# A change to a kernel

A Trainium2 kernel in Tile for eight cores. Each change is traced through the code before it is run; then its result is given, and at the end why.

## The inputs

From the reference program:

~~~python
D_MODEL = 1024
BATCH = 1
SEQ = 1024
DEPTH = 2
GRID_W = 64
CTX_LEN = 256
N_HEADS = 8
N_KV_HEADS = 2
HEAD_DIM = 64
GROUP = N_HEADS // N_KV_HEADS
ATTN_W = N_HEADS * HEAD_DIM
KV_W = N_KV_HEADS * HEAD_DIM
SHORT_W = 512
SHORT_K = 3
CONF_W = 512
CONF_K = 31
N_BRANCH = 3
Q_BLOCK = 128
ROPE_THETA = 10000.0
RMS_EPS = 1e-6
LN_EPS = 1e-5
SPLIT_SIZES = (ATTN_W, KV_W, KV_W, ATTN_W,
               SHORT_W, SHORT_W, SHORT_W, SHORT_W,
               CONF_W, CONF_W, CONF_W,
               N_BRANCH * D_MODEL)
D_IN = sum(SPLIT_SIZES)
K_LO = ATTN_W
V_HI = ATTN_W + 2 * KV_W
kernel_name = "hybrid_gqa_shortconv_conformer_dit_block"
_drawn_inputs = setup_float32
def setup_float32(seed: int = 0) -> dict:
    key = jax.random.key(0)
    ks = jax.random.split(key, 24)
    f32 = jnp.float32
    beta = (8.0 * DEPTH) ** -0.25
    def nrm(k, shape, scale):
        return jax.random.normal(k, shape, f32) * scale
    return {
        "x": nrm(ks[0], (BATCH, SEQ, D_MODEL), 1.0),
        "c": nrm(ks[1], (BATCH, D_MODEL), 1.0),
        "ctx": nrm(ks[2], (BATCH, CTX_LEN, D_MODEL), 1.0),
        "c_ctx": nrm(ks[3], (D_MODEL,), 1.0),
        "w_mod": nrm(ks[4], (DEPTH, D_MODEL, 3 * D_MODEL), D_MODEL ** -0.5),
        "b_mod": nrm(ks[5], (DEPTH, 3 * D_MODEL), 0.02),
        "w_in": nrm(ks[6], (DEPTH, D_MODEL, D_IN), D_MODEL ** -0.5),
        "q_gain": 1.0 + nrm(ks[7], (DEPTH, HEAD_DIM), 0.02),
        "k_gain": 1.0 + nrm(ks[8], (DEPTH, HEAD_DIM), 0.02),
        "w_proj_attn": nrm(ks[9], (DEPTH, ATTN_W, D_MODEL), beta * ATTN_W ** -0.5),
        "w_short_conv": nrm(ks[10], (DEPTH, SHORT_K, SHORT_W), SHORT_K ** -0.5),
        "w_proj_short": nrm(ks[11], (DEPTH, SHORT_W, D_MODEL), beta * SHORT_W ** -0.5),
        "w_conf_dw": nrm(ks[12], (DEPTH, CONF_K, CONF_W), CONF_K ** -0.5),
        "b_conf_dw": nrm(ks[13], (DEPTH, CONF_W), 0.02),
        "conf_ln_g": 1.0 + nrm(ks[14], (DEPTH, CONF_W), 0.02),
        "conf_ln_b": nrm(ks[15], (DEPTH, CONF_W), 0.02),
        "w_proj_conf": nrm(ks[16], (DEPTH, CONF_W, D_MODEL), beta * CONF_W ** -0.5),
        "b_proj_conf": nrm(ks[17], (DEPTH, D_MODEL), 0.02),
        "w_out": nrm(ks[18], (DEPTH, D_MODEL, D_MODEL), beta * D_MODEL ** -0.5),
        "post_ln_g": 1.0 + nrm(ks[19], (DEPTH, D_MODEL), 0.02),
        "post_ln_b": nrm(ks[20], (DEPTH, D_MODEL), 0.02),
    }
def setup_float32(seed=0):
    import zlib
    import numpy as np
    out = dict(_drawn_inputs(seed))
    spreads = {}
    factors = {'ctx': 8.0,
     'c_ctx': 6.027,
     'b_mod': 6.147,
     'q_gain': 8.0,
     'k_gain': 8.0,
     'b_conf_dw': 8.0,
     'conf_ln_g': 58.661,
     'conf_ln_b': 53.441,
     'b_proj_conf': 35.364}
    for name, (base, spread) in spreads.items():
        noise = np.random.default_rng([zlib.crc32(name.encode()), seed]).standard_normal(out[name].shape)
        drawn = base * np.exp(spread * noise) if base else spread * noise
        out[name] = __import__('jax').numpy.asarray(drawn.astype(out[name].dtype))
    for name, factor in factors.items():
        out[name] = (out[name] * factor).astype(out[name].dtype)
    return out
def setup_inputs():
    return {k: jnp.asarray(v).astype(jnp.bfloat16) for k, v in setup_float32(0).items()}
~~~

## The kernel

This version passes the check below. Parts that the changes do not touch are left out, as marked.

~~~python
import numpy as np
import ml_dtypes
import concourse.bass as bass
from concourse import mybir
from concourse.replica_groups import get_dma_mask_from_physical, logical_to_physical_core_id
from concourse.libnrt import PhysicalAddress
BF = mybir.dt.bfloat16
F32 = mybir.dt.float32
I32 = mybir.dt.int32
AF = mybir.ActivationFunctionType
OP = mybir.AluOpType
AX = mybir.AxisListType
GROUPS = [list(range(8))]
ALPHA = (2.0 * 2) ** 0.25
O_Q, O_KV, O_ZA, O_SB, O_SC, O_SH, O_ZS, O_CA, O_CG, O_ZC, O_G = (
    0, 512, 768, 1280, 1792, 2304, 2816, 3328, 3840, 4352, 4864)
KA, KVV, KC, KVC, KL, KW = 0, 256, 386, 450, 482, 546
def input_shard_spec():
    r = ("core_a", "core_b", "hbm")
    return {
        "x": (None, r, None),
        "ctx": (None, r, None),
        "w_mod": (None, None, r),
        "b_mod": (None, r),
    }
C_ID, C_PERM, C_1, C_MK, C_BLK, C_M32, C_N = 0, 128, 256, 259, 263, 265, 297
def _consts():
    p = np.arange(128)
# ... lines 29 to 31 left out
    for i in range(3):
        c[:, C_1 + i] = 1.0 / (512 << i)
    for i in range(4):
        c[i, C_MK + i] = -1.0
        c[64 + i, C_MK + i] = -1.0
    c[p, C_BLK + p // 64] = 0.5 / 64
    c[p, C_M32 + p % 32] = 1.0
    return c.astype(ml_dtypes.bfloat16)
def _rope():
    n = np.arange(1024)
    fr = 10000.0 ** (-np.arange(16) / 16.0)
    tab = np.zeros((8, 128, 256), np.float32)
    for f in range(128):
        d = f % 64
        pos = (n // 64) if d < 32 else (n % 64)
        ang = pos * fr[d % 16]
        sgn = -1.0 if (d % 32) < 16 else 1.0
        tab[:, f, 0:128] = np.cos(ang).reshape(8, 128)
        tab[:, f, 128:256] = (sgn * np.sin(ang)).reshape(8, 128)
    return tab
def kernel(tc, ins, outs):
    nc = tc.nc
    V, S, G, PE = nc.vector, nc.scalar, nc.gpsimd, nc.tensor
# ... lines 55 to 61 left out
    with st:
        P1 = st.enter_context(tc.sbuf_pool(name="persist", bufs=1))
        W2 = st.enter_context(tc.sbuf_pool(name="work2", bufs=2))
        WP = st.enter_context(tc.sbuf_pool(name="weights", bufs=1))
        PP = st.enter_context(tc.psum_pool(name="pproj", bufs=3))
        PS = st.enter_context(tc.psum_pool(name="patt", bufs=3))
        PO = st.enter_context(tc.psum_pool(name="pacc", bufs=2))
        RING = 12 * 8192
        ring = [0, 0]
        def wtile(shape):
            n = 2 * int(np.prod(shape[1:]))
            off = ring[1] if ring[1] + n <= RING else 0
            ring[0] += 1
            ring[1] = off + n
            i = ring[0]
            return WP.tile(shape, BF, name=f"w{i}", tag=f"w{i}", offset=off)
        chain = []
        mods = []
        def wdma(out_, in_, depth=3):
            h = out_.shape[1] // 2
            for a in (0, h):
                d = nc.sync.dma_start(out=out_[:, a:a + h], in_=in_[:, a:a + h])
                if len(chain) == 5:
                    tc.add_manual_dep(d.ins, mods[0].ins.name, mybir.DependencyInfo(mybir.DependencyClass.Sync, mybir.DependencyReason.DATA), reason="modulation first")
                if len(chain) >= depth:
                    tc.add_manual_dep(d.ins, chain[-depth].ins.name, mybir.DependencyInfo(mybir.DependencyClass.Sync, mybir.DependencyReason.DATA), reason="queue depth")
                chain.append(d)
        def pproj(dt=F32, n=512):
            return PP.tile([128, n], dt, name="pp", tag="pp")
        st.enter_context(tc.manual_schedule(engines={mybir.EngineType.PE}))
        c_rows = P1.tile([16, 128], BF, name="c_rows")
        b_rows = P1.tile([6, 128], BF, name="b_rows")
        nc.sync.dma_start(out=c_rows[0:8, :], in_=ins["c"][0].rearrange("(k p) -> k p", p=128))
        cst = P1.tile([128, C_N], BF, name="cst")
# ... lines 96 to 98 left out
        x_nat = P1.tile([128, 1024], BF, name="x_nat", tag="tA")
        ctx_nat = P1.tile([32, 1024], BF, name="ctx_nat", tag="tB")
# ... lines 101 to 106 left out
        prm = P1.tile([100, 128], BF, name="prm")
        row = 0
        R = {}
# ... lines 110 to 113 left out
        rope = P1.tile([128, 256], F32, name="rope")
        dwr = []
        for l in range(2):
            t = P1.tile([128, 128], BF, name=f"dwr{l}")
            V.memset(t[:], 0.0)
            dwr.append(t)
        def load_params_a():
            nc.sync.dma_start(out=rope[:], in_=rope_d[bass.ds(pid_s, 1)].squeeze(0))
        def load_params_b():
            row = 4
            for nm, n in (("w_short_conv", 24), ("b_conf_dw", 8), ("conf_ln_g", 8), ("conf_ln_b", 8),
                          ("b_proj_conf", 16), ("post_ln_g", 16), ("post_ln_b", 16)):
                src = ins[nm]
                src = src.rearrange("l k (c p) -> (l k c) p", p=128) if nm == "w_short_conv" else \
                    src.rearrange("l (c p) -> (l c) p", p=128)
                G.dma_start(out=prm[row:row + n, :], in_=src)
                R[nm] = row
                row += n
        def load_dwr(l):
            w = ins["w_conf_dw"][l]
            for j in range(4):
                nm_ = 8 if j < 3 else 7
                nc.sync.dma_start(out=dwr[l][0:16 * nm_, 32 * j:32 * j + 32],
                                  in_=w[bass.ds(j, nm_, 4), :].rearrange("m (a i) -> m a i", i=32))
        def wchunk_cols(l, col, n):
            t = wtile([128, 8, n])
            wdma(t[:, :, 0:n], ins["w_in"][l].rearrange("(k p) n -> p k n", p=128)[:, :, col:col + n])
            return t
        pc = pproj(BF, 1024)
        pw0 = PS.tile([128, 512], F32, name="pw", tag="ps")
        def heat0(n):
            for _ in range(n):
                PE.matmul(pw0[:, 0:256], ident, cst[:, 0:256], start=True, stop=True, skip_group_check=True)
        heat0(5)
        PE.transpose(pc[:, 0:16], c_rows[0:16, :], ident[0:16, 0:16])
        cth = P1.tile([128, 16], F32, name="cth")
        S.activation(cth[:], pc[:, 0:16], AF.Tanh, scale=0.5)
        csi0 = P1.tile([128, 16], F32, name="csi0")
        V.scalar_tensor_tensor(csi0[:], cth[:], 1.0, pc[:, 0:16], OP.add, OP.mult)
        csk = P1.tile([128, 8, 4], BF, name="csk")
# ... lines 154 to 157 left out
        bmT = P1.tile([128, 6], F32, name="bmT")
        modc = [P1.tile([128, 24, 2], F32, name=f"modc{l}") for l in range(2)]
        def mod_layer(l, wm):
# ... lines 161 to 169 left out
            snd = P1.tile([128, 3, 2], F32, name=f"mod_tx{l}")
# ... lines 171 to 173 left out
            with tc.collective(replica_groups=GROUPS, shared_outs=[dst], sems=1, stream="mod") as cc:
                (rs,) = cc.sems
                inc = cc.remote_dma_broadcast_einops(dst, snd[:].rearrange("p c v -> p (c v)"), remote_sem=rs, repeat="R p c -> S p R c")
                cc.wait_inc(rs, inc, acquire=[dst])
        def mod_cols(l):
            V.tensor_scalar(modc[l][:, 8:16, :], modc[l][:, 8:16, :], 1.0, None, OP.add)
            V.tensor_scalar(modc[l][:, 16:24, :], modc[l][:, 16:24, :], 0.5, None, OP.mult)
# ... lines 181 to 183 left out
        xT = P1.tile([128, 8, 160], BF, name="xT", tag="xT")
        axT = P1.tile([128, 8, 160], BF, name="axT")
# ... lines 186 to 198 left out
        prT = P1.tile([128, 100], F32, name="prT")
        shT = P1.tile([128, 24], BF, name="shT")
        hcb = P1.tile([128, 8], F32, name="hcb")
        hcg = P1.tile([128, 8], F32, name="hcg")
        def params_a():
            pd = pproj(BF, 1024)
            PE.transpose(pd[:, 0:4], prm[0:4, :], ident[0:4, 0:4])
            V.tensor_copy(prT[:, 0:4], pd[:, 0:4])
        def params_b():
            pd = pproj(BF, 1024)
            PE.transpose(pd[:, 0:100], prm[:], ident[0:100, 0:100])
            V.tensor_copy(prT[:, 4:100], pd[:, 4:100])
            a = R["w_short_conv"]
            V.tensor_scalar(shT[:], pd[:, a:a + 24], 0.5, None, OP.mult)
            V.tensor_scalar(hcb[:], prT[:, R["conf_ln_b"]:R["conf_ln_b"] + 8], 0.5, None, OP.mult)
            V.tensor_scalar(hcg[:], prT[:, R["conf_ln_g"]:R["conf_ln_g"] + 8], 0.5, None, OP.mult)
        params_a()
        mkf = P1.tile([128, 4], F32, name="mkf")
        V.tensor_copy(mkf[:], cst[:, C_MK:C_MK + 4])
        permf = P1.tile([128, 128], F32, name="permf")
        V.tensor_copy(permf[:], perm)
        qa = [P1.tile([128, 4, 160], BF, name=f"qa{g}") for g in range(2)]
        kvs = P1.tile([128, KW], BF, name="kvs")
        kvrx = P1.tile([128, 8, KW], BF, name="kvrx")
        vc = P1.tile([128, 2, 130], BF, name="vc")
# ... lines 224 to 232 left out
        hrx = P1.tile([128, 10, 256], BF, name="hrx")
        V.memset(hrx[:, 0, :], 0.0)
        V.memset(hrx[:, 9, :], 0.0)
        hs = P1.tile([128, 4, 64], BF, name="hs")
        V.memset(hs[:], 0.0)
        hp = P1.tile([128, 4, 224], BF, name="hp")
        V.memset(hp[:], 0.0)
        sp = P1.tile([128, 4, 164], BF, name="sp")
        load_params_b()
        def pcol(nm, l, i=0, n=None):
            nn = {"b_proj_conf": 8, "post_ln_g": 8, "post_ln_b": 8, "q_gain": 1, "k_gain": 1}.get(nm, 4)
            c0 = R[nm] + l * nn + i
            return prT[:, c0:c0 + (n or 1)]
        u = P1.tile([128, 8, 160], BF, name="u")
        ulo = P1.tile([128, 8, 32], BF, name="ulo")
        ah1 = P1.tile([128, 8, 128], BF, name="ah1")
        def warm(n, rhs, lhsT=None):
            pw = PS.tile([128, 512], F32, name="pw", tag="ps")
            w = int(np.prod(rhs.shape[1:]))
            o = pw[:, 0:w] if len(rhs.shape) == 2 else pw[:, 0:w].rearrange("p (a b) -> p a b", a=rhs.shape[1])
            for _ in range(n):
                PE.matmul(o, ident if lhsT is None else lhsT, rhs, start=True, stop=True, skip_group_check=True)
        def rsqrt(h, n, dsts, between=lambda: None):
            y = W2.tile([128, n], F32, name="nw_y", tag=f"nwy{n}")
            t = W2.tile([128, n], F32, name="nw_t", tag=f"nwt{n}")
            V.tensor_scalar(y[:].bitcast(I32), h.bitcast(I32), -0.5, float(0x5F3759DF - (1 << 22)), OP.mult, OP.add)
            between()
            for it in range(2):
                if n <= 2:
                    for c in range(n):
                        V.scalar_tensor_tensor(t[:, c:c + 1], y[:, c:c + 1], y[:, c:c + 1], h[:, c:c + 1], OP.mult, OP.mult)
                else:
                    V.tensor_tensor(t[:], y[:], y[:], OP.mult)
                    V.tensor_tensor(t[:], t[:], h, OP.mult)
                between()
                if it == 0:
                    V.scalar_tensor_tensor(y[:], t[:], 1.5, y[:], OP.subtract, OP.mult)
                else:
                    for d_ in dsts:
                        V.scalar_tensor_tensor(d_, t[:], 1.5, y[:], OP.subtract, OP.mult)
        def ln_cols(zt, zq, nk, ones, cx, heat=None):
            n = 2 if cx else 1
            nt = 160 if cx else 128
            pst = pproj()
            if heat:
                warm(heat[0], zq[:, 2:4, :])
            for a, src, on in ((0, zt, ones[0]), (n, zq, ones[1])):
                for c in range(n):
                    for k in range(nk):
                        PE.matmul(pst[:, a + c:a + c + 1], src[:, k, 32 * c:32 * c + 128], on, start=(k == 0), stop=(k == nk - 1))
            if heat:
                warm(heat[1], zq[:, 6:8, :])
            mn = W2.tile([128, n], F32, name="lnm", tag=f"lnm{n}")
            V.tensor_copy(mn[:], pst[:, 0:n])
            x = W2.tile([128, n], F32, name="lnx", tag=f"lnx{n}")
            V.scalar_tensor_tensor(x[:], mn[:], 0.5, mn[:], OP.mult, OP.mult)
            V.scalar_tensor_tensor(x[:], pst[:, n:2 * n], 0.5e-5, x[:], OP.add, OP.subtract)
            yb = W2.tile([128, 2, n], BF, name="lnyb", tag=f"lnyb{n}")
            rsqrt(x[:], n, [yb[:, 0, :]])
            V.tensor_tensor(yb[:, 1, :], mn[:], yb[:, 0, :], OP.mult)
            if heat:
                ab = ln_bcast(yb, n, nt)
                warm(heat[2], zq[:, 4:6, :], yb[:, 0, 0:1].to_broadcast([128, 128]))
                return lambda: ab
            return lambda: ln_bcast(yb, n, nt)
        def ln_bcast(yb, n, nt):
            pb = pproj()
            for i in range(2):
                for c in range(n):
                    PE.matmul(pb[:, nt * i + 128 * c:nt * i + 128 * c + (32 if c else 128)], yb[:, i, c:c + 1].to_broadcast([128, 128]),
                              ident[:, 96:128] if c else ident, start=True, stop=True)
            ab = W2.tile([128, 2, 160], BF, name="lnab", tag="lnab")
            S.activation(ab[:, :, 0:nt], pb[:, 0:2 * nt].rearrange("p (i n) -> p i n", n=nt), AF.Copy)
            return ab
        def make_D(l):
            pd = pproj(BF, 1024)
            PE.transpose(pd[:, 0:128], dwr[l][:], ident)
            wd = P1.tile([128, 128], BF, name="wd", tag="wd")
            V.tensor_scalar(wd[:], pd[:, 0:128], 0.5, None, OP.mult)
            D = P1.tile([128, 128, 32], BF, name="D", tag="D")
            mk = cst[:, C_M32:C_M32 + 32].unsqueeze(1)
            for i in range(4):
                G.tensor_tensor(D[:, 32 * i:32 * i + 32, :], wd[:, 32 * i:32 * i + 32].unsqueeze(2).to_broadcast([128, 32, 32]),
                                mk.to_broadcast([128, 32, 32]), OP.mult)
            return D
        def make_sg(l):
            sg = P1.tile([128, 12, 128], BF, name="sg", tag="sg")
            src = shT[:, 12 * l:12 * l + 12]
            G.affine_select(out=sg[:], in_=src.unsqueeze(2).to_broadcast([128, 12, 128]),
                            pattern=[[0, 12], [-1, 128]], compare_op=OP.is_equal, fill=0.0, base=0, channel_multiplier=1)
            return sg
        heat0(8)
        mod_cols(0)
        uc32 = P1.tile([128, 8, 32], F32, name="uc32")
# ... lines 327 to 336 left out
        def layer(l):
# ... lines 338 to 345 left out
            def mm(ps, w, n):
                for k in range(8):
                    PE.matmul(ps, w(k), u[:, k, 0:n], start=(k == 0), stop=(k == 7))
            def proj(w, cols, n):
                ps = pproj()
                v = ps[:, 0:len(cols) * n].rearrange("p (c n) -> p c n", n=n)
                for i, c in enumerate(cols):
                    mm(v[:, i, :], (lambda k: w[:, k, 128 * c:128 * c + 128]), n)
                return v
            def norm_stat(pv, n, cx):
                nn = 160 if cx else 128
                sq = W2.tile([128, 4, 160], BF, name="sq", tag="sq", bufs=1)
                S.activation(sq[:, 0:n, 0:nn], pv, AF.Square)
                nc_ = 4 * n if cx else 2 * n
                pss = PO.tile([128, 512], F32, name="pss", tag="po")
                for j in range(n):
                    PE.matmul(pss[:, 2 * j:2 * j + 2], sq[:, j, 0:128], blk2, start=True, stop=True)
                    if cx:
                        PE.matmul(pss[:, 2 * n + 2 * j:2 * n + 2 * j + 2], sq[:, j, 32:160], blk2, start=True, stop=True)
                x = W2.tile([128, 16], F32, name="ssx", tag="ssxc")
                V.tensor_scalar(x[:, 0:nc_], pss[:, 0:nc_], 0.5e-6, None, OP.add)
                y = W2.tile([128, 16], F32, name="ssy", tag="ssy")
                yhl = W2.tile([128, 2, 16], BF, name="yhl", tag="yhl")
                rsqrt(x[:, 0:nc_], nc_, [yhl[:, 0, 0:nc_], y[:, 0:nc_]])
                V.tensor_tensor(yhl[:, 1, 0:nc_], y[:, 0:nc_], yhl[:, 0, 0:nc_], OP.subtract)
                return yhl
            def norm_rope(pv, n, j0, ntot, yhl, cx, gain, sink):
                nn = 160 if cx else 128
                py = PO.tile([128, 512], F32, name="py", tag="po")
                yv = py[:, 0:n * nn].rearrange("p (c n) -> p c n", n=nn)
                for i in range(n):
                    for hl in range(2):
                        for c in range(2 if cx else 1):
                            for g in range(2):
                                col = 2 * ntot * c + 2 * (j0 + i) + g
                                PE.matmul(yv[64 * g:64 * g + 64, i, 128 * c:128 * c + (32 if c else 128)], yhl[:, hl, col:col + 1].to_broadcast([128, 64]),
                                          ident[:, 96:128] if c else ident, start=(hl == 0 and c == 0), stop=(hl == 1), skip_group_check=True)
                qdt = F32 if l == 0 else BF
                qn = W2.tile([128, n, nn], qdt, name="qn", tag="qn")
                V.scalar_tensor_tensor(qn[:], pv, gain, yv, OP.mult, OP.mult)
                return lambda: rope_stage(qn, n, ntot, sink)
            def rope_stage(qn, n, ntot, sink):
                pr = PO.tile([128, 512], F32, name="pr", tag="po")
                prv = pr[:, 0:n * 128].rearrange("p (c n) -> p c n", n=128)
                PE.matmul(prv, permf[:] if l == 0 else perm, qn[:, :, 0:128], start=True, stop=True)
                t1 = W2.tile([128, n, 128], F32, name="rt1", tag="rt", bufs=3)
                cosb = rope[:, 0:128].unsqueeze(1).to_broadcast([128, n, 128])
                sinb = rope[:, 128:256].unsqueeze(1).to_broadcast([128, n, 128])
                (V if ntot == 1 else G).tensor_tensor(t1[:], qn[:, :, 0:128], cosb, OP.mult)
                t2 = W2.tile([128, n, 128], F32, name="rt2", tag="rt", bufs=3)
                V.tensor_tensor(t2[:], prv, sinb, OP.mult)
                sink(t1, t2, qn)
# ... lines 398 to 414 left out
            def ksink(t1, t2, qn):
                V.tensor_tensor(kvs[0:64, 0:128], t1[0:64, 0, :], t2[0:64, 0, :], OP.add)
                V.tensor_tensor(kvs[64:128, 128:256], t1[64:128, 0, :], t2[64:128, 0, :], OP.add)
                for g in range(2):
                    b = slice(64 * g, 64 * g + 64)
                    V.tensor_copy(kvs[b, KC + 32 * g:KC + 32 * g + 32], qn[b, 0, 128:160])
                    if l == 0:
                        V.tensor_tensor(kvs[b, KL + 32 * g:KL + 32 * g + 32], qn[b, 0, 128:160], kvs[b, KC + 32 * g:KC + 32 * g + 32], OP.subtract)
            qraw = P1.tile([128, 4, 160], F32, name="qraw")
            def q_proj(h):
                ps = pproj()
                v = ps[:, 0:2 * nt].rearrange("p (c n) -> p c n", n=nt)
                for i in range(2):
                    j = 2 * h + i
                    for k in range(8):
                        for g in range(2):
                            PE.matmul(v[64 * g:64 * g + 64, i, :], w_q[:, k, 256 * g + 64 * j:256 * g + 64 * j + 64], u[:, k, 0:nt], start=(k == 0), stop=(k == 7))
                qe = S.activation(qraw[:, 2 * h:2 * h + 2, 0:nt], v, AF.Copy)
            def qsink(j0):
                def f(t1, t2, qn):
                    jj = slice(j0, j0 + 2)
                    V.tensor_tensor(qa[0][0:64, jj, 0:128], t1[0:64], t2[0:64], OP.add)
                    G.tensor_tensor(qa[1][64:128, jj, 0:128], t1[64:128], t2[64:128], OP.add)
                    if l == 0:
                        V.tensor_copy(qa[0][0:64, jj, 128:160], qn[0:64, :, 128:160])
                        G.tensor_copy(qa[1][64:128, jj, 128:160], qn[64:128, :, 128:160])
                return f
            kraw = P1.tile([128, 1, 160], F32, name="kraw")
# ... lines 443 to 451 left out
            def conf_g(h):
                pg = proj(w_cg, [2 * h, 2 * h + 1], nt)
                tg = W2.tile([128, 2, 160], BF, name="tg", tag="ev", bufs=3)
                te = S.activation(tg[:, :, 0:nt], pg, AF.Tanh, scale=0.5)
                tgs[h] = tg
                if l == 0 and h == 1:
                    ax = S.activation(axT[:], xT[:], AF.Copy, scale=ALPHA)
                    tc.add_manual_dep(ax.ins, te.ins.name, mybir.DependencyInfo(mybir.DependencyClass.Sync, mybir.DependencyReason.DATA), reason="not needed yet")
            def conf_a(h):
                tg = tgs[h]
                pa = proj(w_ca, [2 * h, 2 * h + 1], nt)
                V.scalar_tensor_tensor(hp[:, 2 * h:2 * h + 2, 15:143], tg[:, :, 0:128], 1.0, pa[:, :, 0:128], OP.add, OP.mult)
                if l == 0:
                    V.scalar_tensor_tensor(hp[:, 2 * h:2 * h + 2, 173:205], tg[:, :, 128:160], 1.0, pa[:, :, 128:160], OP.add, OP.mult)
# ... lines 466 to 486 left out
            W = {}
            def short_a(h):
                if h == 0:
                    W["sc"] = wchunk_cols(l, O_SC, 512)
                pg = proj(W["sc"], [2 * h, 2 * h + 1], nt)
                tg = W2.tile([128, 2, 160], BF, name="tg2", tag="tg2")
                S.activation(tg[:, :, 0:nt], pg, AF.Copy)
                W["tg", h] = tg
            def short_b(h):
                if h == 0:
                    W["sh"] = wchunk_cols(l, O_SH, 512)
                pa = proj(W["sh"], [2 * h, 2 * h + 1], nt)
                tg = W["tg", h]
                V.tensor_tensor(sp[:, 2 * h:2 * h + 2, 1:129], tg[:, :, 0:128], pa[:, :, 0:128], OP.mult)
                if l == 0:
                    V.tensor_tensor(sp[:, 2 * h:2 * h + 2, 131:163], tg[:, :, 128:160], pa[:, :, 128:160], OP.mult)
# ... lines 503 to 521 left out
            gt = P1.tile([128, 24, 160], BF, name="gt", tag="gt")
            def gate_unit(q, h):
                if h == 0:
                    W["g", q] = wchunk_cols(l, O_G + 512 * q, 512)
                pg = proj(W["g", q], [2 * h, 2 * h + 1], nt)
                S.activation(gt[:, 4 * q + 2 * h:4 * q + 2 * h + 2, 0:nt], pg, AF.Tanh, scale=0.5)
            def silu_unit(col, name, h):
                if h == 0:
                    W[name] = wchunk_cols(l, col, 512)
                    W[name + "t"] = P1.tile([128, 4, 160], BF, name=name, tag=name)
                t = W[name + "t"]
                pz = proj(W[name], [2 * h, 2 * h + 1], nt)
                th = W2.tile([128, 2, 160], BF, name="th", tag="ev", bufs=3)
                S.activation(th[:, :, 0:nt], pz, AF.Tanh, scale=0.5)
                V.scalar_tensor_tensor(t[:, 2 * h:2 * h + 2, 0:nt], th[:, :, 0:nt], 1.0, pz, OP.add, OP.mult)
            nv = 190 if l == 0 else 128
            hw = nv + 28
            H = [P1.tile([128, 4, 218], BF, name=f"H{q}") for q in range(4)]
            hc2 = P1.tile([128, 4, 160], BF, name="hc2")
            hq = P1.tile([128, 4, 160], BF, name="hq")
            def halo_in():
# ... lines 543 to 553 left out
                for q in range(4):
                    for j in range(4):
                        d_, s_ = H[q][32 * j:32 * j + 32, :, 0:hw], hp[32 * q:32 * q + 32, :, j:j + hw]
                        (V if j < 2 else G).tensor_copy(d_, s_)
            def conv_unit(c):
                Dv = W["D"][:].rearrange("p (m c q) i -> p m c q i", m=8, q=4)
                pcv = pproj()
                for m_ in range(8):
                    for q in range(4):
                        PE.matmul(pcv[32 * q:32 * q + 32, 0:nv], Dv[:, m_, c, q, :], H[q][:, c, 4 * m_:4 * m_ + nv], start=(m_ == 0), stop=(m_ == 7), tile_position=(0, 32 * q))
                b_ = pcol("b_conf_dw", l, c)
                V.tensor_scalar(hc2[:, c, 0:128], pcv[:, 0:128], b_, None, OP.add)
                if l == 0:
                    V.tensor_scalar(hc2[:, c, 128:160], pcv[:, 158:190], b_, None, OP.add)
                V.tensor_tensor(hq[:, c, 0:nt], hc2[:, c, 0:nt], hc2[:, c, 0:nt], OP.mult)
            def conf_ln():
                W["cln"] = ln_cols(hc2, hq, 4, (cst[:, C_1:C_1 + 1], cst[:, C_1 + 1:C_1 + 2]), cxq)
            def conf_ln2():
                ab = W["cln"]()
                hn = hc2
                V.tensor_tensor(hn[:, :, 0:nt], hc2[:, :, 0:nt], ab[:, 0:1, 0:nt].to_broadcast([128, 4, nt]), OP.mult)
                V.tensor_tensor(hn[:, :, 0:nt], hn[:, :, 0:nt], ab[:, 1:2, 0:nt].to_broadcast([128, 4, nt]), OP.subtract)
                s1 = P1.tile([128, 4, 160], BF, name="s1", tag="s1")
                for c in range(4):
                    th = W2.tile([128, 160], BF, name="thc", tag="thc")
                    S.activation(th[:, 0:nt], hn[:, c, 0:nt], AF.Tanh, scale=hcg[:, 4 * l + c:4 * l + c + 1], bias=hcb[:, 4 * l + c:4 * l + c + 1])
                    yy = W2.tile([128, 160], BF, name="yyc", tag="yyc")
                    V.tensor_scalar(yy[:, 0:nt], hn[:, c, 0:nt], pcol("conf_ln_g", l, c), pcol("conf_ln_b", l, c), OP.mult, OP.add)
                    V.scalar_tensor_tensor(s1[:, c, 0:nt], th[:, 0:nt], 1.0, yy[:, 0:nt], OP.add, OP.mult)
                W["s1"] = s1
            yb = P1.tile([128, 4, 160], BF, name="yb")
            yc = P1.tile([128, 4, 160], BF, name="yc")
            ya = P1.tile([128, 4, 160], BF, name="ya")
            def yc_unit():
                V.scalar_tensor_tensor(yc[:, :, 0:nt], W["s1"][:, :, 0:nt], 0.25, W["szct"][:, :, 0:nt], OP.mult, OP.mult)
            def sb_unit(h):
                if h == 0:
                    W["sb"] = wchunk_cols(l, O_SB, 512)
                pb = proj(W["sb"], [2 * h, 2 * h + 1], nt)
                ss = W["szst"]
                V.tensor_tensor(ss[:, 2 * h:2 * h + 2, 0:nt], pb, ss[:, 2 * h:2 * h + 2, 0:nt], OP.mult)
            nv2 = 162 if l == 0 else 128
            def short_conv(h):
                ss = W["szst"]
                pcv = pproj()
                pv = pcv[:, 0:2 * nv2].rearrange("p (c n) -> p c n", n=nv2)
                for i in range(2):
                    c = 2 * h + i
                    for k in range(3):
                        PE.matmul(pv[:, i, :], W["sg"][:, 4 * k + c, :], sp[:, c, k:k + nv2], start=(k == 0), stop=(k == 2))
                V.tensor_tensor(yb[:, 2 * h:2 * h + 2, 0:128], pv[:, :, 0:128], ss[:, 2 * h:2 * h + 2, 0:128], OP.mult)
                if l == 0:
                    V.tensor_tensor(yb[:, 2 * h:2 * h + 2, 128:160], pv[:, :, 130:162], ss[:, 2 * h:2 * h + 2, 128:160], OP.mult)
            wos = []
            def load_wo():
                for h in range(2):
                    wo = wtile([128, 8, 512])
                    wdma(wo[:], ins["w_out"][l].rearrange("(k p) n -> p k n", p=128)[:, :, 512 * h:512 * h + 512])
                    wos.append(wo)
            def gate_wo():
                gr = P1.tile([128, 2, 512], BF, name="gr", tag="tA")
                gbf = P1.tile([128, 8], BF, name="gbf")
                V.tensor_copy(gbf[:].unsqueeze(2), modc[1][:, 16:24, 0:1])
                for h in range(2):
                    pg = pproj()
                    for i in range(4):
                        PE.matmul(pg[:, 128 * i:128 * i + 128], gbf[:, 4 * h + i:4 * h + i + 1].to_broadcast([128, 128]), ident, start=True, stop=True)
                    S.activation(gr[:, h, :], pg[:], AF.Copy)
                W["gr"] = gr
            def gate_wo_piece(i):
                h, k = i // 4, 2 * (i % 4)
                w_ = wos[h][:, k:k + 2, :]
                V.tensor_tensor(w_, w_, W["gr"][:, h, :].unsqueeze(1).to_broadcast([128, 2, 512]), OP.mult)
            def mod_next():
                wm1 = wtile([128, 8, 384])
                wdma(wm1[:, :, 0:384], ins["w_mod"][1].rearrange("(k p) n -> p k n", p=128))
                mod_layer(1, wm1)
                load_dwr(1)
            def U(f, *a):
                return lambda: f(*a)
            def seq(*fs):
                def run():
                    for f in fs:
                        f()
                return run
# ... lines 639 to 651 left out
            def fl(n=1):
                for _ in range(n):
                    if fill:
                        fill.pop(0)()
            def ctx_v():
                vcc = W2.tile([128, 8, 32], BF, name="vcc", tag="vcc", bufs=1)
                V.tensor_copy(vcc[:], kvrx[:, :, KVC:KVC + 32])
                pt_ = pproj(BF, 1024)
                for i in range(2):
                    PE.transpose(pt_[:, 128 * i:128 * i + 128], vcc[:, 4 * i:4 * i + 4, :].rearrange("p a b -> p (a b)"), ident)
                for t in range(2):
                    S.activation(vc[:, t, :].rearrange("p (g d) -> p g d", g=2)[:, :, 0:64], pt_[:, 128 * t:128 * t + 128].rearrange("p (g d) -> p g d", g=2), AF.Copy)
            fl(4 if last else 2)
            mx = W2.tile([128, 8, 3], F32, name="mx", tag="mx")
            for j in range(4):
                for q in range(2):
                    for g in range(2):
                        lo = 64 * g
                        ps = PS.tile([128, 512], F32, name="ps", tag="ps")
# ... lines 671 to 676 left out
            for jp in range(2):
                for g in range(2):
                    lo = 64 * g
                    ps = PS.tile([128, 512], F32, name="ps", tag="ps")
# ... lines 681 to 685 left out
            m = W2.tile([128, 8], BF, name="m", tag="m")
            V.tensor_reduce(m[:], mx[:], AX.X, OP.max)
            if l == 0:
                mc = W2.tile([32, 8], BF, name="mc", tag="mc")
                for jp in range(2):
                    for g in range(2):
                        lo = 64 * g
                        ps = PS.tile([128, 512], F32, name="ps", tag="ps")
# ... lines 694 to 699 left out
            for g in range(2):
                a0 = 64 - 64 * g
                pm = PS.tile([128, 512], F32, name="ps", tag="ps")[a0:a0 + 4, 0:160]
# ... lines 703 to 712 left out
            pog = [PO.tile([128, 512], F32, name="po", tag="po") for g in range(2)]
            steps = [(r, g) for r in range(10) for g in range(2)]
            pts = {}
            def score(r, g):
                ps = PS.tile([128, 512], F32, name="ps", tag="ps")
# ... lines 718 to 725 left out
                pt = W2.tile([128, 512], BF, name="pt", tag="pt", bufs=4)
                S.activation(pt[:], ps[:], AF.Exp, scale=0.125)
                pts[r, g] = pt
            def pvmm(r, g):
                pt = pts.pop((r, g))
                rhs = kvrx[:, r, KVV + 65 * g:KVV + 65 * g + 65] if r < 8 else vc[:, r - 8, 65 * g:65 * g + 65]
                for j in range(4):
                    PE.matmul(pog[g][:, 65 * j:65 * j + 65], pt[:, 128 * j:128 * j + 128], rhs, start=(r == 0 and j == 0), stop=(r == 9), skip_group_check=True)
# ... lines 734 to 739 left out
            if l == 0:
                ptc = []
                for t in range(2):
                    ps = PS.tile([128, 512], F32, name="ps", tag="ps")
# ... lines 744 to 748 left out
                    pt = W2.tile([128, 512], BF, name="pt", tag="pt", bufs=4)
# ... lines 750 to 755 left out
            oN = P1.tile([128, 8, 64], BF, name="oN")
            for g in range(2):
                pv = pog[g][:, 0:260].rearrange("p (j d) -> p j d", d=65)
                rec = W2.tile([128, 4], F32, name="rec", tag="rec")
                V.reciprocal(rec[:].unsqueeze(2), pv[:, :, 64:65])
                V.tensor_tensor(oN[:, 4 * g:4 * g + 4, :], pv[:, :, 0:64], rec[:].unsqueeze(2).to_broadcast([128, 4, 64]), OP.mult)
            if l == 0:
                oNc = P1.tile([32, 8, 64], BF, name="oNc")
                for g in range(2):
                    poc = PS.tile([128, 512], F32, name="ps", tag="ps")
# ... lines 766 to 769 left out
                    rec = W2.tile([128, 4], F32, name="rec", tag="rec")
# ... lines 771 to 781 left out
            mg = P1.tile([128, 8, 160], BF, name="mg")
            def br(b, w, yv, d0):
# ... lines 784 to 788 left out
                mt = W2.tile([128, 2, 160], BF, name="mt", tag="mt", bufs=5)
                g_ = gt[:, 8 * b + d0:8 * b + d0 + 2, 0:nt]
                if b == 2:
                    cb = W2.tile([128, 2, 160], BF, name="cb", tag="ev", bufs=3)
# ... lines 793 to 799 left out
            pT = PO.tile([128, 1024], BF, name="pT", tag="po")
# ... lines 801 to 803 left out
            if l == 0:
                pT2 = PO.tile([128, 1024], BF, name="pT2", tag="po")
# ... lines 806 to 817 left out
            if not last:
                mod_cols(1)
                AB = P1.tile([128, 4, 8], F32, name="AB")
# ... lines 821 to 824 left out
                agb = P1.tile([128, 2, 8], F32, name="agb")
                V.tensor_scalar(agb[:, 0, :], pcol("post_ln_g", 0, 0, 8), ALPHA, None, OP.mult)
                V.tensor_scalar(agb[:, 1, :], pcol("post_ln_b", 0, 0, 8), ALPHA, None, OP.mult)
                z = P1.tile([128, 8, 160], BF, name="z")
                zq = P1.tile([128, 8, 160], BF, name="zq", tag="xT")
                def wo_one(d):
                    v = pproj()[:, 0:nt]
                    for k in range(8):
                        PE.matmul(v, wos[d // 4][:, k, 128 * (d % 4):128 * (d % 4) + 128], mg[:, k, 0:nt], start=(k == 0), stop=(k == 7))
                    return v
                def wo_mm(d0, ks, v=None):
                    if v is None:
                        v = pproj()[:, 0:2 * nt].rearrange("p (c n) -> p c n", n=nt)
                    for i in range(2):
                        d = d0 + i
                        for k in ks:
                            PE.matmul(v[:, i, :], wos[d // 4][:, k, 128 * (d % 4):128 * (d % 4) + 128], mg[:, k, 0:nt], start=(k == 0 and i == 0), stop=(k == 7), skip_group_check=True)
                    return v
                for d0 in range(0, 8, 2):
                    if d0 == 0:
                        pow_ = [wo_mm(0, range(6)), wo_mm(2, range(6))]
                        wo_mm(0, range(6, 8), pow_[0])
                        wo_mm(2, range(6, 8), pow_[1])
                    v = pow_[d0 // 2] if d0 < 4 else wo_mm(d0, range(8)) if d0 < 6 else None
                    vs = [v[:, 0, :], v[:, 1, :]] if v is not None else [wo_one(d0), wo_one(d0 + 1)]
                    for i in range(2):
                        d = d0 + i
                        V.scalar_tensor_tensor(z[:, d, 0:128], vs[i][:, 0:128], modc[0][:, 16 + d, 0:1], axT[:, d, 0:128], OP.mult, OP.add)
                        V.scalar_tensor_tensor(z[:, d, 128:160], vs[i][:, 128:160], modc[0][:, 16 + d, 1:2], axT[:, d, 128:160], OP.mult, OP.add)
                        if d0 == 6:
                            S.activation(zq[:, d, :], z[:, d, :], AF.Square)
                    if d0 < 6:
                        S.activation(zq[:, d0:d0 + 2, :], z[:, d0:d0 + 2, :], AF.Square)
                pst = pproj()
                def stat(src, col, on, ks):
                    for c in range(2):
                        for k in ks:
                            PE.matmul(pst[:, col + c:col + c + 1], src[:, k, 32 * c:32 * c + 128], on, start=(k == 0 and col + c == 0), stop=(k == 7), skip_group_check=True)
                o1, o2 = cst[:, C_1 + 1:C_1 + 2], cst[:, C_1 + 2:C_1 + 3]
                stat(z, 0, o1, range(6))
                stat(zq, 2, o2, range(6))
                stat(z, 0, o1, range(6, 8))
                mb = W2.tile([128, 2], BF, name="lnmb", tag="lnmb", bufs=1)
                S.activation(mb[:], pst[:, 0:2], AF.Copy)
                stat(zq, 2, o2, range(6, 8))
                pbm, pbr = pproj(), pproj()
                def bcast(pb, src):
                    for c in range(2):
                        PE.matmul(pb[:, 128 * c:128 * c + (32 if c else 128)], src[:, c:c + 1].to_broadcast([128, 128]), ident[:, 96:128] if c else ident, start=True, stop=True)
                bcast(pbm, mb)
                warm(11, zq[:, 6:8, :])
                mn = W2.tile([128, 2], F32, name="lnm", tag="lnm2")
                V.tensor_copy(mn[:], pst[:, 0:2])
                x = W2.tile([128, 2], F32, name="lnx", tag="lnx2")
                V.scalar_tensor_tensor(x[:], mn[:], 0.5, mn[:], OP.mult, OP.mult)
                V.scalar_tensor_tensor(x[:], pst[:, 2:4], 0.5e-5, x[:], OP.add, OP.subtract)
                ab = W2.tile([128, 2, 160], BF, name="lnab", tag="lnab")
                S.activation(ab[:, 1, :], pbm[:, 0:160], AF.Copy)
                zn = z
                cx_, lt = slice(128, 160), slice(0, 128)
                G.tensor_tensor(z[:, :, cx_], z[:, :, cx_], ab[:, 1:2, cx_].to_broadcast([128, 8, 32]), OP.subtract)
                subs = list(range(8))
                def sub():
                    if subs:
                        k = subs.pop(0)
                        V.tensor_tensor(z[:, k, lt], z[:, k, lt], ab[:, 1, lt], OP.subtract)
                yb = W2.tile([128, 2], BF, name="lnyb", tag="lnyb2")
                rsqrt(x[:], 2, [yb[:]], between=sub)
                while subs:
                    sub()
                bcast(pbr, yb)
                S.activation(ab[:, 0, :], pbr[:, 0:160], AF.Copy)
                warm(9, zq[:, 4:6, :], yb[:, 0:1].to_broadcast([128, 128]))
                G.tensor_tensor(z[:, :, cx_], z[:, :, cx_], ab[:, 0:1, cx_].to_broadcast([128, 8, 32]), OP.mult)
                for op_, a_ in ((OP.mult, AB[:, 2, :]), (OP.add, AB[:, 3, :])):
                    dst = u if op_ == OP.add else z
                    G.tensor_tensor(dst[:, :, cx_], z[:, :, cx_], a_.unsqueeze(2).to_broadcast([128, 8, 32]), op_)
                for k in range(0, 8, 2):
                    V.tensor_tensor(zn[:, k:k + 2, lt], z[:, k:k + 2, lt], ab[:, 0:1, lt].to_broadcast([128, 2, 128]), OP.mult)
                for d in range(8):
                    if d in (0, 1, 3, 5):
                        S.activation(u[:, d, lt], zn[:, d, lt], AF.Identity, scale=AB[:, 0, d:d + 1], bias=AB[:, 1, d:d + 1])
                    else:
                        V.tensor_scalar(u[:, d, lt], zn[:, d, lt], AB[:, 0, d:d + 1], AB[:, 1, d:d + 1], OP.mult, OP.add)
                pend.append((zn, agb))
            else:
                gb = P1.tile([128, 2, 1024], BF, name="gb", tag="D")
                S.dma_start(out=gb[:, 0, :], in_=ins["post_ln_g"][1:2, :].to_broadcast([128, 1024]))
                S.dma_start(out=gb[:, 1, :], in_=ins["post_ln_b"][1:2, :].to_broadcast([128, 1024]))
                bst = P1.tile([128, 3, 6], F32, name="bst")
                pos = {}
                for n_, (a, b) in enumerate(((0, 512), (512, 896), (896, 1024))):
                    po = (PO if n_ < 2 else PS).tile([128, 512], F32, name="po", tag="po" if n_ < 2 else "ps")
# ... lines 918 to 927 left out
                COLS = ((0, 256), (256, 640), (640, 1024))
                fo = P1.tile([128, 1024], BF, name="fo", tag="tB")
                fr = WP.tile([128, 7 * 1024], BF, name="fr", tag="fr", offset=ring[1] if ring[1] + 14336 <= RING else 0)
                ftb = P1.tile([128, 1024], F32, name="ftb", tag="gt")
                with tc.manual_schedule(engines={mybir.EngineType.DVE, mybir.EngineType.PE}):
                    mv = P1.tile([128, 2], F32, name="mv")
                    V.bn_aggr(mv[:], bst[:].rearrange("p a b -> p (a b)"))
                    x = P1.tile([128, 1], F32, name="fx")
                    V.tensor_scalar(x[:], mv[:, 1:2], 0.5, 0.5e-5, OP.mult, OP.add)
                    def norm_mul(a, b):
                        V.scalar_tensor_tensor(ftb[:, a:b], pos[a, b] if (a, b) in pos else pos[a], mv[:, 0:1], gb[:, 0, a:b], OP.subtract, OP.mult)
                    y = P1.tile([128, 1], F32, name="fy")
                    pieces = [(0, 128), (128, 256), (256, 384)]
                    rsqrt(x[:], 1, [y[:]], between=lambda: norm_mul(*pieces.pop(0)) if pieces else None)
                    def norm_add(a, b):
                        V.scalar_tensor_tensor(fo[:, a:b], ftb[:, a:b], y[:], gb[:, 1, a:b], OP.mult, OP.add)
                    norm_add(0, 256)
                    norm_mul(384, 512)
                    norm_mul(512, 640)
                    norm_add(256, 640)
                    norm_mul(640, 896)
                    norm_mul(896, 1024)
                    norm_add(640, 1024)
                G.memset(fr[:].bitcast(F32), 0.0)
# ... lines 952 to 954 left out
                        def phys(r):
                            return logical_to_physical_core_id(arm.logical - me + r, arm.node_id_4, trn_type="TRN2")
# ... lines 957 to 975 left out
~~~

## The check

Each version is built for the chip and then run in the instruction-level simulator with its race detector on. The run must end, and the outputs must be finite and agree with the reference within bounds. A version can fail by a data race, a semaphore race, a deadlock, NaN or inf, wrong values, a read of memory that it has not written, or a refusal by the build. The simulator fills memory that was never written with NaN and refuses most reads of bytes that still belong to an earlier tile. Tile gives a tile its slot at its first write; tiles of one tag take their slots in the order in which the code first writes them, while other ready work may be reordered; a deadlock over slots is found when the kernel is built.

## Change 1, to the kernel above

~~~diff
--- before.py
+++ after.py
@@ -253,23 +253,9 @@
             for _ in range(n):
                 PE.matmul(o, ident if lhsT is None else lhsT, rhs, start=True, stop=True, skip_group_check=True)
         def rsqrt(h, n, dsts, between=lambda: None):
-            y = W2.tile([128, n], F32, name="nw_y", tag=f"nwy{n}")
-            t = W2.tile([128, n], F32, name="nw_t", tag=f"nwt{n}")
-            V.tensor_scalar(y[:].bitcast(I32), h.bitcast(I32), -0.5, float(0x5F3759DF - (1 << 22)), OP.mult, OP.add)
-            between()
-            for it in range(2):
-                if n <= 2:
-                    for c in range(n):
-                        V.scalar_tensor_tensor(t[:, c:c + 1], y[:, c:c + 1], y[:, c:c + 1], h[:, c:c + 1], OP.mult, OP.mult)
-                else:
-                    V.tensor_tensor(t[:], y[:], y[:], OP.mult)
-                    V.tensor_tensor(t[:], t[:], h, OP.mult)
+            for d_ in dsts:
+                G.tensor_scalar(d_, h, -0.5, 0.7071067811865476, OP.pow, OP.mult)
                 between()
-                if it == 0:
-                    V.scalar_tensor_tensor(y[:], t[:], 1.5, y[:], OP.subtract, OP.mult)
-                else:
-                    for d_ in dsts:
-                        V.scalar_tensor_tensor(d_, t[:], 1.5, y[:], OP.subtract, OP.mult)
         def ln_cols(zt, zq, nk, ones, cx, heat=None):
             n = 2 if cx else 1
             nt = 160 if cx else 128
~~~

### Trace

1. Contents of the diff, in one hunk.
 - Removed: W2 tiles `nw_y` (tags `nwy{n}`) and `nw_t` (tags `nwt{n}`).
 - Removed: the VectorE seed written through I32 bitcasts, and the two-trip Newton loop.
 - Removed with that loop: `between()` after the seed and once in each trip.
 - Added: a loop `for d_ in dsts:` with one `G.tensor_scalar(d_, h, -0.5, 0.7071067811865476, OP.pow, OP.mult)`. It touches `h` and each destination on GpSimd.
 - Kept: one `between()` line, which now lies inside `for d_ in dsts:`.

2. Does the formula give the same number? The old seed is -0.5 times the bits of h plus 0x5F3759DF - 2^22. Doubling h adds 2^23 to its bits, and half of that is 2^22, so the seed approximates 1/sqrt(2h). In the first trip t = y·y·h, near 0.5, and y becomes (t - 1.5)·y, the negative of the refined value. The second trip multiplies by another negative factor, so the sign returns to plus. The result is (2h)^-0.5 = 0.70710678·h^-0.5, and the new line computes h^-0.5 and then multiplies by 0.70710678. The value is kept, slightly more exact than before.

3. Can h be zero or negative? In `ln_cols`, x = (var + 1e-5)/2. In `norm_stat`, x = 0.5·mean square + 0.5e-6. In the last layer, x = 0.5·var + 0.5e-5. All are positive apart from rounding in a variance difference, which the old code met as well with the same x. The pow brings no new NaN source for positive h.

4. Are the operands legal for GpSimd? GpSimd cannot touch PSUM, as the Trainium skill says on its PSUM page. Every `h` is checked:
 - `x[:]` from W2 in `ln_cols`;
 - `x[:, 0:nc_]` from W2 in `norm_stat`;
 - `x[:]` from W2 in the layer 0 output norm;
 - `x[:]` named `fx` from P1 in the last layer.

 All are SBUF. The destinations are `yb[:, 0, :]`, `yhl[:, 0, 0:nc_]`, `y[:, 0:nc_]`, `yb[:]` and `y[:]`, also SBUF. Both scalars are immediates. Whether pow has a GpSimd form the Trainium skill does not say; nothing printed refuses it.

5. Which waits move? Readers on VectorE, such as `V.tensor_tensor(yhl[:, 1, 0:nc_], y[:, 0:nc_], yhl[:, 0, 0:nc_], OP.subtract)`, formerly followed a writer on their own engine and now follow GpSimd. These are ordinary tile accesses, so Tile derives the read-after-write semaphores from its access history. The two GpSimd instructions in `norm_stat` write different tiles and both only read x, so neither depends on the other. No raw semaphore was in the removed block.

6. Do the removed tags starve a pool? Tags `nwy*` and `nwt*` had no user outside `rsqrt`. Dropping them frees a few bytes in W2, and no other tag's order changes.

7. How many times does `between` run now? Formerly it ran once after the seed and once per Newton trip: 1 + 2 = 3, whatever the number of destinations. Now it runs `len(dsts)` times. Callers:
 - `ln_cols` passes one destination and the default no-op, so nothing is lost.
 - `norm_stat` passes two destinations and the no-op, so nothing is lost.
 - The layer 0 output norm passes `[yb[:]]` and `between=sub`: one call instead of three.
 - The last layer passes `[y[:]]` and a lambda popping `pieces`: one call instead of three.

8. Does layer 0 lose work from fewer `sub` calls? `subs` starts as 0..7. One call does k = 0, leaving seven. Right after comes `while subs:` with `sub()`, which performs k = 1 to 7. All eight subtractions on `z[:, k, lt]` are done before the multiplications by `ab[:, 0:1, lt]`. That line closes the question for layer 0.

9. Does the last layer have such a drain? `pieces = [(0, 128), (128, 256), (256, 384)]`. With one destination the lambda runs once: `norm_mul(0, 128)`. Pieces (128, 256) and (256, 384) stay in the list. The lines after `rsqrt` are the definition of `norm_add`, then `norm_add(0, 256)`, `norm_mul(384, 512)`, `norm_mul(512, 640)`, `norm_add(256, 640)`, `norm_mul(640, 896)`, `norm_mul(896, 1024)`, `norm_add(640, 1024)`. None pops `pieces` again. The writes of `ftb` by column are therefore 0–127, then 384–1023, and columns 128–383 get no writer.

10. Who reads those columns? `norm_add(0, 256)` issues `V.scalar_tensor_tensor(fo[:, 0:256], ftb[:, 0:256], y[:], gb[:, 1, 0:256], ...)`, which reads columns 128–255. `norm_add(256, 640)` reads 256–383. A later fill cannot help the first read: the block lies within `tc.manual_schedule` for DVE and PE, in code order, and no later line names these columns anyway.

11. What do the bytes hold? `ftb` is `P1.tile([128, 1024], F32, name="ftb", tag="gt")` in a pool with bufs=1. The tag's other tile is `gt`, [128, 24, 160] in BF, 7680 bytes per partition; `ftb` takes 4096. Columns 128–255 are bytes 512–1023 of that slot, which held the tanh gates written by `gate_unit`. `ftb` gets the slot at its first write, `norm_mul(0, 128)`, and bytes 512–1023 are never rewritten as `ftb`. They still belong to the earlier `gt` tile, so the simulator refuses the read at `norm_add(0, 256)`, before the values of `fo` could be compared.

12. Could something earlier stop the run? The new GpSimd writes in layers 0 and 1 (steps 2 to 6) have ordered readers. `norm_mul(0, 128)` needs only `mv`, `gb` and the projection in PSUM, and `norm_add` waits for `y` from GpSimd, whose input x comes from VectorE earlier. No cycle appears.

13. Weighing. The missing two pieces of `ftb` are certain on every schedule, since the trip count of `between` is fixed while the code is built. A refusal of pow on GpSimd would come earlier, but no printed line supports it. Wrong values would be the consequence only if the stale read were allowed. The forecast is a read of bytes that still hold the `gt` tile, first at `norm_add(0, 256)` in the last layer.

Verdict before the run: it reads memory that it has not written, or goes out of bounds (chance of passing: 3 in 100).

### Result

The version was refused by the build.

~~~text
AssertionError: tensor_scalar on nc.gpsimd: op0=pow and op1=mult must each be one of bypass, add, subtract, mult, max, min, is_equal, is_gt, is_ge, is_le, is_lt, the Pool engine's TENSOR_SCALAR op set (neuron-cc: NCC_IXCG966 "Instruction engine check failed (Pool)"; a bit-vector op pair is a Vector-engine-only form there, NCC_IBIR766). not_equal and the bit-vector ops run on nc.vector.tensor_scalar; divide, pow, mod and abs_max on neither engine's tensor_scalar
~~~

## Why change 1 failed

Another version passed the same check. Against the failing version (the hunks that bear on the fault; 5 others are left out):

~~~diff
--- before.py
+++ after.py
@@ -252,10 +252,10 @@
             o = pw[:, 0:w] if len(rhs.shape) == 2 else pw[:, 0:w].rearrange("p (a b) -> p a b", a=rhs.shape[1])
             for _ in range(n):
                 PE.matmul(o, ident if lhsT is None else lhsT, rhs, start=True, stop=True, skip_group_check=True)
-        def rsqrt(h, n, dsts, between=lambda: None):
-            for d_ in dsts:
-                G.tensor_scalar(d_, h, -0.5, 0.7071067811865476, OP.pow, OP.mult)
-                between()
+        mhalf = P1.tile([128, 16], F32, name="mhalf")
+        V.memset(mhalf[:], -0.5)
+        def rsqrt(dst, x, n):
+            G.tensor_tensor(dst, x, mhalf[:, 0:n], OP.pow)
         def ln_cols(zt, zq, nk, ones, cx, heat=None):
             n = 2 if cx else 1
             nt = 160 if cx else 128
@@ -919,12 +915,13 @@
                     mv = P1.tile([128, 2], F32, name="mv")
                     V.bn_aggr(mv[:], bst[:].rearrange("p a b -> p (a b)"))
                     x = P1.tile([128, 1], F32, name="fx")
-                    V.tensor_scalar(x[:], mv[:, 1:2], 0.5, 0.5e-5, OP.mult, OP.add)
+                    V.tensor_scalar(x[:], mv[:, 1:2], 1e-5, None, OP.add)
                     def norm_mul(a, b):
                         V.scalar_tensor_tensor(ftb[:, a:b], pos[a, b] if (a, b) in pos else pos[a], mv[:, 0:1], gb[:, 0, a:b], OP.subtract, OP.mult)
                     y = P1.tile([128, 1], F32, name="fy")
-                    pieces = [(0, 128), (128, 256), (256, 384)]
-                    rsqrt(x[:], 1, [y[:]], between=lambda: norm_mul(*pieces.pop(0)) if pieces else None)
+                    rsqrt(y[:], x[:], 1)
+                    for a in (0, 128, 256):
+                        norm_mul(a, a + 128)
                     def norm_add(a, b):
                         V.scalar_tensor_tensor(fo[:, a:b], ftb[:, a:b], y[:], gb[:, 1, a:b], OP.mult, OP.add)
                     norm_add(0, 256)
~~~

`rsqrt` now issues `G.tensor_scalar(d_, h, -0.5, 0.7071067811865476, OP.pow, OP.mult)`. The message repeats that pair, op0=pow and op1=mult. It gives the rule: each op of a GpSimd `tensor_scalar` must be one of bypass, add, subtract, mult, max, min and five compares; not_equal is not among them. `OP.mult` is in the set and `OP.pow` is not. The message adds that pow is on neither engine's `tensor_scalar`, so moving the line to `V` would be refused as well.

The assertion concerns one instruction's form. Shapes, values and order play no part, so whichever caller of `rsqrt` is traced first meets it, and the build ends there. The rule comes from the message.

The repair issues `G.tensor_tensor(dst, x, mhalf[:, 0:n], OP.pow)`, with -0.5 held in a [128, 16] tile filled by `V.memset(mhalf[:], -0.5)`. That is another instruction, and the build accepts it with pow, so the refused form is gone rather than hidden. The constant 0.7071067811865476 leaves `rsqrt` too, so no second op is needed. The `rsqrt` before the change had no pow at all: it used a bitcast seed with mult, add and subtract on `V`.

On a chip. The build refuses this version, so no program exists and nothing reaches a chip.

The trace in hindsight. Step 4 went wrong. It checked memories and immediates, then closed with "Whether pow has a GpSimd form the Trainium skill does not say; nothing printed refuses it." That was taken as leave. Steps 12 and 13 built on that: 12 found nothing to stop the run earlier, and 13 set the refusal aside because "no printed line supports it". The printed code could not state the op set, but it gave a warning: no other printed line uses `OP.pow` or `G.tensor_scalar`, and the removed code reached the result by a seed and two Newton trips, without a power.

The second fault, in steps 7 to 11, is sound by count. `between()` fell from three calls to one, so two of the three `pieces` never reach `norm_mul` and `ftb` columns 128 to 383 get no writer. How the simulator would report that was not seen, since this version never ran, so the refusal of a read that step 11 forecasts stays unconfirmed. The passing version lacks it: `for a in (0, 128, 256):` with `norm_mul(a, a + 128)` writes all three.

To carry over. When a change puts an ALU op into an instruction form and engine where the kernel has not used it, check that op against that form's op set on that engine before following data flow. Here pow is refused in `tensor_scalar` on GpSimd but accepted in `tensor_tensor`.
